# A change to a kernel

A Trainium2 kernel in Tile. Each change is traced through the code before it is run; then its result is given, and at the end why.

## The inputs

From the reference program:

~~~python
D_MODEL = 1024
BATCH = 1
SEQ = 1024
DEPTH = 2
DEC_BATCH = 1
DEC_SEQ = 64
PAST_LEN = 512
CHUNK = 64
EPS = 1e-6
SSD_HEADS = 16
SSD_HEAD_DIM = 64
SSD_INNER = SSD_HEADS * SSD_HEAD_DIM
SSD_GROUPS = 2
SSD_STATE = 128
SSD_CONV = 4
SSD_CONV_DIM = SSD_INNER + 2 * SSD_GROUPS * SSD_STATE
SC_WIDTH = 1024
SC_CONV = 3
AB_PROJ = SSD_INNER + SSD_CONV_DIM + SSD_HEADS + 3 * SC_WIDTH
AB_OUT = SSD_INNER + SC_WIDTH
LRU_WIDTH = 1024
LRU_HEADS = 4
LRU_BW = LRU_WIDTH // LRU_HEADS
LRU_CONV = 4
LRU_C = 8.0
D_FF = 2816
FFN_CONV = 3
kernel_name = "hybrid_ssd_shortconv_rglru_stream_step"
~~~

The reference program's inputs, by name, type and shape:

~~~text
x_prompt: float32 [1, 1024, 1024]
x_sample: float32 [1, 64, 1024]
state_ssd_conv: float32 [1, 3, 1536]
state_ssd: float32 [1, 16, 64, 128]
state_sconv: float32 [1, 2, 1024]
state_lru_conv: float32 [1, 3, 1024]
state_lru: float32 [1, 1024]
state_ffn_conv: float32 [2, 1, 2, 2816]
norm_mix: float32 [2, 1024]
norm_ffn: float32 [2, 1024]
norm_final: float32 [1024]
ab_w_in: float32 [1024, 5648]
ssd_conv_w: float32 [4, 1536]
ssd_conv_b: float32 [1536]
ssd_dt_bias: float32 [16]
ssd_a_log: float32 [16]
ssd_d: float32 [16]
ssd_norm: float32 [1024]
sc_conv_w: float32 [3, 1024]
sc_conv_b: float32 [1024]
ab_w_out: float32 [2048, 1024]
lru_w_in: float32 [1024, 2048]
lru_conv_w: float32 [4, 1024]
lru_conv_b: float32 [1024]
lru_wa: float32 [4, 256, 256]
lru_ba: float32 [4, 256]
lru_wx: float32 [4, 256, 256]
lru_bx: float32 [4, 256]
lru_lambda: float32 [1024]
lru_w_out: float32 [1024, 1024]
ffn_w_in: float32 [2, 1024, 5632]
ffn_conv_w: float32 [2, 3, 2816]
ffn_conv_b: float32 [2, 2816]
ffn_w_out: float32 [2, 2816, 1024]
~~~

## The kernel

This version passes the check below. Parts that the changes do not touch are left out, as marked.

~~~python
import numpy as np
import concourse.bacc as bacc
import concourse.bass as bass
import concourse.tile as tile
from concourse import mybir
from concourse.bass_utils import run_bass_kernel_spmd
F = mybir.dt.float32
R = mybir.dt.float32r
AF = mybir.ActivationFunctionType
OP = mybir.AluOpType
P = 128
D = 1024
KT = D // P
L = 1024
LS = 64
PAD = 4
S0 = L + PAD
T = S0 + LS
NB = 3
BL = T // NB
NCH = L // P
H = 16
FT = 22
EPS = 1e-6
CONVS = {"ssd": (12, 4), "sc": (8, 3), "lru": (8, 4), "ffn0": (FT, 3), "ffn1": (FT, 3)}
def columns():
    at, n = {}, 0
    for k in ("mix0", "mix1", "fn0", "fn1", "fin", "ssdn"):
        at[k] = n
        n += KT
# ... lines 31 to 34 left out
        at[k] = n
        n += c
    return at, n
AT, NPAR = columns()
def b3(t):
    return t[:, 0:T].rearrange("p (b n) -> p b n", b=NB)
def program(nc, tc, a, ctx):
    V, S, G, TE = nc.vector, nc.scalar, nc.gpsimd, nc.tensor
    const = ctx.enter_context(tc.tile_pool(name="const", bufs=1))
    sl = ctx.enter_context(tc.tile_pool(name="sl", bufs=1))
    wp = ctx.enter_context(tc.tile_pool(name="wp", bufs=1))
    sm = ctx.enter_context(tc.tile_pool(name="sm", bufs=1))
    pm = ctx.enter_context(tc.tile_pool(name="pm", bufs=2, space=bass.MemoryType.PSUM))
    pa = ctx.enter_context(tc.tile_pool(name="pa", bufs=2, space=bass.MemoryType.PSUM))
    dram = ctx.enter_context(tc.tile_pool(name="dram", bufs=1, space=bass.MemoryType.DRAM))
    n_of = {}
    def slot(tag, bufs, dt=F, cols=T):
        n_of[tag] = n_of.get(tag, 0) + 1
        return sl.tile([P, cols], dt, tag=tag, bufs=bufs, name=f"{tag}{n_of[tag]}")
    def xg(dt=R, cols=T):
        return slot("xg", 24, dt, cols)
    def xr(dt=F, cols=T):
        return xg(dt, cols)
    def ring(dt=F, cols=T):
        return slot("ring", 8, dt, cols)
    def wk(cols=T):
        return slot("wk", 5, F, cols)
    def conv_buffer():
        return slot("wk", 5, F, T + PAD)
    def small(shape, tag, bufs=1, dt=F):
        n_of[tag] = n_of.get(tag, 0) + 1
        return sm.tile(shape, dt, tag=tag, bufs=bufs, name=f"{tag}{n_of[tag]}")
    def psum():
        n_of["pm"] = n_of.get("pm", 0) + 1
        return pm.tile([P, NB, 512], F, tag="pm", name=f"pm{n_of['pm']}")
    def aux():
        n_of["pa"] = n_of.get("pa", 0) + 1
        return pa.tile([P, 4, P], F, tag="pa", name=f"pa{n_of['pa']}")
    def scratch(name, shape):
        return dram.tile(shape, F, name=name, tag=name)
    par = const.tile([P, NPAR], F, name="par")
    nc.scalar.dma_start(par, a["par"])
    idm = const.tile([P, 2, P], F, name="idm")
    nc.scalar.dma_start(idm, a["idm"])
    ident, tri = idm[:, 0], idm[:, 1]
    ones = const.tile([P, P], F, name="ones")
    G.memset(ones, 1.0)
    eps = const.tile([P, 1], F, name="eps")
    G.memset(eps, EPS)
    def col(key, i=0, n=1, rows=P):
        return par[0:rows, AT[key] + i:AT[key] + i + n]
    half = CONVS["ssd"][0] * (CONVS["ssd"][1] + 1)
    V.tensor_scalar_mul(col("ssd_w", 0, half), col("ssd_w", 0, half), 0.5)
    V.tensor_scalar_mul(col("ba", 0, 16), col("ba", 0, 16), 0.5)
    keep = {k: const.tile([P, n, 2, w - 1], F, name="keep_" + k) for k, (n, w) in CONVS.items()}
    keep_lru = const.tile([P, 8, 2], F, name="keep_lru")
    def weights(src):
        out = []
        n = n_of["w"] = n_of.get("w", 0) + 1
        raws = wp.tile([P, 1024], F, tag="raw", bufs=2, name=f"raw{n}")
        nc.sync.dma_start(raws, src)
        for i in range(2):
            n = n_of["w"] = n_of.get("w", 0) + 1
            raw = raws[:, i * 512:(i + 1) * 512]
            h = wp.tile([P, 512], R, tag="wh", bufs=6, name=f"wh{n}")
            l = wp.tile([P, 512], R, tag="wl", bufs=5, name=f"wl{n}")
            S.activation(h, raw, AF.Copy)
            V.tensor_sub(l, raw, h.bitcast(F))
            out.append((h, l))
        return out
    def piece(w, j):
        at = slice(j % 4 * P, (j % 4 + 1) * P)
        return w[j // 4][0][:, at], w[j // 4][1][:, at]
    between, ticks = [], {"n": 0}
    def step():
        if between:
            try:
                next(between[0])
            except StopIteration:
                between.pop(0)
    def tick():
        ticks["n"] += 1
        if ticks["n"] % 2 == 0 or len(between) > 1:
            step()
    def rest():
        while between:
            step()
    def product(ps, terms):
        n = len(terms) * 3
        i = 0
        for (wh, wl), (xh, xl) in terms:
            for w, x in ((wh, xh), (wl, xh), (wh, xl)):
                for b in range(NB):
                    TE.matmul(ps[:, b, 0:BL], w, x[:, b * BL:(b + 1) * BL], start=i == 0, stop=i == n - 1)
                i += 1
            tick()
    ahead, split_last = {}, {}
    def prefetch(key):
        ahead[key] = weights(a[key[0]][key[1:]])
    def project(key, xs):
        if key not in ahead:
            prefetch(key)
        w = ahead.pop(key)
        ps = psum()
        product(ps, [(piece(w, k), xs[k]) for k in range(KT)])
        return ps[:, :, 0:BL]
    def split(src, make):
        h, l = make(R), make(R)
        S.activation(h, src, AF.Copy)
        V.tensor_sub(l, src, h.bitcast(F))
        return h, l
    def split_scaled(src, scale, make):
        h, l = make(R), make(R)
        S.activation(h, src, AF.Copy, scale=scale)
        split_last[0] = V.scalar_tensor_tensor(l, src, scale, h.bitcast(F), op0=OP.mult, op1=OP.subtract).ins
        return h, l
    def sum_square(ss, src, first, by=V):
        if first:
            S.activation(ss, src, AF.Square)
        else:
            sq = wk()
            S.activation(sq, src, AF.Square)
            by.tensor_add(ss, ss, sq)
    def rms(ss, width):
        v, r, out = wk(), wk(), ss
        for b in range(NB):
            at = slice(b * BL, (b + 1) * BL)
            ps = aux().rearrange("p a b -> p (a b)")[:, 0:BL]
            TE.matmul(ps, ones, ss[:, at], start=True, stop=True)
            rstd(ps, v[:, at], r[:, at], out[:, at], width)
        return out
    def rstd(sums, v, r, out, width):
        S.activation(r, sums, AF.Abs_reciprocal_sqrt, bias=eps, scale=1.0 / width)
        V.tensor_scalar(v, sums, 1.0 / width, EPS, op0=OP.mult, op1=OP.add)
        S.activation(out, r, AF.Square)
        V.scalar_tensor_tensor(out, out, -0.5, v, op0=OP.mult, op1=OP.mult)
        V.scalar_tensor_tensor(out, out, 1.5, r, op0=OP.add, op1=OP.mult)
    def history(cb, kind, i):
        n = CONVS[kind][1] - 1
        G.memset(cb[:, 0:PAD], 0.0)
        G.tensor_copy(cb[:, PAD + S0 - n:PAD + S0], col(kind + "_h", i * n, n))
    def conv(cb, kind, i, out):
        w = CONVS[kind][1]
        history(cb, kind, i)
        G.tensor_copy(keep[kind][:, i, 0], cb[:, PAD + L - w + 1:PAD + L])
        G.tensor_copy(keep[kind][:, i, 1], cb[:, PAD + T - w + 1:PAD + T])
        at = PAD - w + 1
        S.activation(out, cb[:, at:at + T], AF.Identity, bias=col(kind + "_b", i), scale=col(kind + "_w", i * w))
        for k in range(1, w):
            V.scalar_tensor_tensor(out, cb[:, at + k:at + k + T], col(kind + "_w", i * w + k), out, op0=OP.mult, op1=OP.add)
    def softplus(x, tmp1, tmp2):
        S.activation(tmp1, x, AF.Abs)
        V.tensor_scalar_min(tmp1, tmp1, 80.0)
        S.activation(tmp2, tmp1, AF.Exp, scale=-1.0)
# ... lines 189 to 194 left out
        S.activation(ln, tmp1, AF.Ln)
        V.scalar_tensor_tensor(tmp1, tmp1, -1.0, tmp2, op0=OP.add, op1=OP.subtract)
        V.tensor_sub(ln, ln, tmp1)
        V.scalar_tensor_tensor(x, x, 0.0, ln, op0=OP.max, op1=OP.add)
    def chunk(xs, ws, XR, done=None, order=range(KT)):
        for m in order:
            ps = psum()
            product(ps, [(piece(w, m), x) for w, x in zip(ws, xs)])
            V.tensor_add(b3(XR[m]), b3(XR[m]), ps[:, :, 0:BL])
            if done:
                done(m)
    class Next:
        def __init__(self, XR, key, make=None, spill=None):
            self.XR, self.key, self.xs, self.spill = XR, key, [], spill
        order = range(KT)
        def operands(self, m):
            self.xs.append(split_scaled(self.XR[m], col(self.key, m), xg))
        def __call__(self, m):
            self.operands(m)
            if self.spill is not None:
                nc.gpsimd.dma_start(self.spill[m], self.XR[m])
            if m == 0:
                self.ss = slot("ss", 2)
            sum_square(self.ss, self.XR[m], m == 0, G)
        def rs(self):
            return rms(self.ss, D)
    HK = KT // 2
    B = [slice(b * BL, (b + 1) * BL) for b in range(NB)]
    PLACE = {"b11": (0, 0), "b21": (0, 1), "b22": (0, 2), "t1": (1, 0), "t2": (1, 1), "t3": (1, 2), "t4": (2, 0), "k0": (2, 1), "k1": (2, 2)}
    class Pairs(Next):
        order = [m for k in range(HK) for m in (k, k + HK)]
        def operands(self, m):
            if m < HK:
                return
            x0, x1 = self.XR[m - HK], self.XR[m]
            w0, w1 = col(self.key, m - HK), col(self.key, m)
            ts, tu = wk(), wk()
            u, t4 = tu[:, B[0]], tu[:, B[1]]
            h, l = zip(*[(xg(), xg()) for _ in range(3)])
            def scaled(i, b, n, x, w, at):
                to = slice(b * BL, (b + n) * BL)
                S.activation(h[i][:, to], x[:, at], AF.Copy, scale=w)
                V.scalar_tensor_tensor(l[i][:, to], x[:, at], w, h[i][:, to].bitcast(F), op0=OP.mult, op1=OP.subtract)
            S.activation(u, x0[:, B[0]], AF.Copy, scale=w0)
            V.scalar_tensor_tensor(ts[:, B[0]], x0[:, B[1]], w0, u, op0=OP.mult, op1=OP.subtract)
            V.scalar_tensor_tensor(ts[:, B[1]], x1[:, B[1]], w1, ts[:, B[0]], op0=OP.mult, op1=OP.subtract)
            V.scalar_tensor_tensor(t4, x1[:, B[0]], w1, ts[:, B[1]], op0=OP.mult, op1=OP.subtract)
            V.tensor_sub(ts[:, B[2]], ts[:, B[1]], u)
            S.activation(h[2][:, B[0]], t4, AF.Copy)
            V.tensor_sub(l[2][:, B[0]], t4, h[2][:, B[0]].bitcast(F))
            scaled(2, 1, 1, x0, w0, B[2])
            scaled(2, 2, 1, x1, w1, B[2])
            S.activation(h[1], ts, AF.Copy)
            V.tensor_sub(l[1], ts, h[1].bitcast(F))
            scaled(0, 0, 1, x0, w0, B[0])
            scaled(0, 1, 2, x1, w1, slice(0, 2 * BL))
            self.xs.append((h, l))
        def part(self, name, k):
            i, b = PLACE[name]
            h, l = self.xs[k]
            return h[i][:, B[b]], l[i][:, B[b]]
    def seven_weights(key0, key1):
        out = []
        raws = []
        for key in (key0, key1):
            n = n_of["w"] = n_of.get("w", 0) + 1
            raw = wp.tile([P, 1024], F, tag="raw", bufs=2, name=f"raw{n}")
            nc.sync.dma_start(raw, a[key[0]][key[1:]])
            raws.append(raw)
        r0, r1 = raws
        lo, hi = slice(0, 512), slice(512, 1024)
        def ready(raw):
            h, l = ring(R, 1024), ring(R, 1024)
            S.activation(h, raw, AF.Copy)
            V.tensor_sub(l, raw, h.bitcast(F))
            out.append((h, l))
        ready(r1)
        V.tensor_add(r1[:, hi], r1[:, lo], r1[:, hi])
        V.tensor_sub(r1[:, lo], r0[:, lo], r1[:, lo])
        ready(r1)
        ready(r0)
        V.tensor_sub(r0[:, lo], r1[:, hi], r0[:, lo])
        V.tensor_sub(r0[:, hi], r0[:, hi], r0[:, lo])
        ready(r0)
        return out
    def seven(ws, X, put, plain):
        ta, tb = psum(), psum()
        pw, pv1, pv0 = ta[:, 0, 0:BL], ta[:, 1, 0:BL], ta[:, 2, 0:BL]
        px, py, pz = tb[:, 0, 0:BL], tb[:, 1, 0:BL], tb[:, 2, 0:BL]
        def mul(ps, terms, first=True):
            n = len(terms) * HK * 3
            i = 0
            for w, half, name in terms:
                for k in range(HK):
                    at = slice((half * HK + k) * P, (half * HK + k + 1) * P)
                    wh, wl = w[0][:, at], w[1][:, at]
                    xh, xl = X.part(name, k)
                    for wx, x in ((wh, xh), (wl, xh), (wh, xl)):
                        TE.matmul(ps, wx, x, start=first and i == 0, stop=i == n - 1, skip_group_check=True)
                        i += 1
        def held(ps):
            n = n_of["cp"] = n_of.get("cp", 0) + 1
            t = wp.tile([P, BL], F, tag="wh", bufs=6, name=f"cp{n}")
            S.activation(t, ps, AF.Copy)
            return t
        a2, s31, a1, s24 = ws
        mul(pw, [(a2, 1, "t4")])
        mul(pv1, [(a2, 0, "k0"), (a2, 1, "k1")])
        w = held(pw)
        mul(pz, [(s31, 1, "t1")])
        plain(1, pv1)
        mul(px, [(a1, 0, "b11")])
        p5 = held(pz)
        mul(pv0, [(a1, 0, "k0"), (a1, 1, "k1")])
        p1 = held(px)
        mul(py, [(a1, 1, "b21")])
        plain(0, pv0)
        mul(px, [(s24, 0, "t2")], False)
        put(0, 0, py, p1)
        mul(pz, [(s24, 1, "b22")], False)
        u2 = held(px)
        mul(px, [(s31, 0, "t3")], False)
        put(0, 1, pz, u2)
        put(1, 0, px, w)
        put(1, 1, px, p5)
    def chunks(n, produce, w_out, XR, done, after):
        tiles = {}
        def flush(i):
            ws = [weights(w_out[i]), weights(w_out[i + 1])]
            if i + 2 == n and after:
                after()
            use = [tiles.pop(i), tiles.pop(i + 1)]
            if i + 2 == n and not after:
                done(use, ws)
            else:
                chunk(use, ws, XR, *((done, done.order) if i + 2 == n else ()))
        for i in range(n):
            tiles[i] = produce(i)
            if i % 2 == 0 and 2 <= i < n - 2:
                flush(i - 2)
        flush(n - 4)
        flush(n - 2)
    w_in = "ab_in"
    xin, XGs = [], []
    for k in range(KT):
        t = xr()
        nc.sync.dma_start(t, a["x"][:, k])
        xin.append(t)
        XGs.append(split_scaled(t, col("mix0", k), xg))
        if k == 0:
            raw_dt = wp.tile([P, 512], F, tag="raw", bufs=2, name="raw_dt")[:, 0:3 * H * KT].rearrange("p (k n) -> p k n", k=KT)
            w_dt = wp.tile([P, 512], R, tag="wh", bufs=6, name="w_dt")[:, 0:3 * H * KT].rearrange("p (k n) -> p k n", k=KT)
            nc.sync.dma_start(raw_dt, a["w_dt"])
            S.activation(w_dt, raw_dt, AF.Copy)
            V.tensor_sub(w_dt[:, :, 2 * H:], raw_dt[:, :, 2 * H:], w_dt[:, :, 0:H].bitcast(F))
        if k == 2:
            prefetch((w_in, 5))
    ss = slot("ss", 2)
    with tc.issue_after(split_last[0]):
        for k in range(KT):
            sum_square(ss, xin[k], k == 0)
    ps = psum()
# ... lines 357 to 367 left out
    RS = rms(ss, D)
    at_d = scratch("at_d", [H, T])
    al_d = scratch("al_d", [H, NCH + 1])
    t1, t2, t3, At, Mk = ring(), ring(), ring(), ring(), ring()
# ... lines 372 to 387 left out
    V.tensor_tensor_scan(At[r16], Mk[r16], t1[r16], 0.0, op0=OP.mult, op1=OP.add)
# ... lines 389 to 398 left out
    def by_token():
        for _ in range(16):
            yield
        for src, dst in ((At, at_t), (dt16, dt_t)):
# ... lines 403 to 414 left out
        S.activation(cd, cd, AF.Exp)
    def silu_conv(i, ps, make):
        cb = conv_buffer()
        V.tensor_mul(b3(cb[:, PAD:]), ps, b3(RS))
# ... lines 419 to 424 left out
    def group_bc(g):
        bt = silu_conv(8 + g, project((w_in, 2 * g), XGs), xr)
        ct = silu_conv(10 + g, project((w_in, 1 + 2 * g), XGs), xr)
        return bt, ct
# ... lines 429 to 450 left out
    ssz = {}
    def heads(i, xs, zz):
        h0 = 2 * i
        Ra, Rb, Re = ring(), ring(), ring()
# ... lines 455 to 462 left out
        def by_head(t, n, c0, rows=P):
            return t[0:rows, c0:c0 + n, h0:h0 + 2].unsqueeze(3).to_broadcast([rows, n, 2, 64])
        def four(t):
            return t.rearrange("p c (h d) -> p c h d", h=2)
# ... lines 467 to 541 left out
        V.scalar_tensor_tensor(zz, zz, 0.5, xs, op0=OP.mult, op1=OP.mult)
# ... lines 543 to 556 left out
        S.activation(t, zz, AF.Tanh, scale=0.5)
        V.scalar_tensor_tensor(zz, t, 1.0, zz, op0=OP.add, op1=OP.mult)
# ... lines 559 to 561 left out
        ps = project((w_in, 20 + 3 * i), XGs)
# ... lines 563 to 566 left out
        ps = project((w_in, 21 + 3 * i), XGs)
        cb = conv_buffer()
# ... lines 569 to 571 left out
        ps = project((w_in, 22 + 3 * i), XGs)
# ... lines 573 to 580 left out
        xs = silu_conv(i, project((w_in, 4 + 2 * i), XGs), ring)
# ... lines 582 to 586 left out
    RS2 = {}
    def residual(src):
        out = []
        for m in Pairs.order:
            t = ring()
            nc.gpsimd.dma_start(t, src(m))
            out.append((m, t))
        return [t for _, t in sorted(out, key=lambda x: x[0])]
    XR = residual(lambda m: a["x"][:, m])
    def ab_tile(i):
        y = wk()
        if i < 8:
            nc.gpsimd.dma_start(y, ysc_d[i])
        else:
            nc.gpsimd.dma_start(y, yz_d[i - 8])
            V.scalar_tensor_tensor(y, y, col("ssdn", i - 8), RS2[0], op0=OP.mult, op1=OP.mult)
        if i == 6:
            rest()
            RS2[0] = rms(ssz[0], D)
        return split(y, xg)
    def ffn(layer, X, done, after):
        kind = f"ffn{layer}"
        h_d = scratch(f"h_d{layer}", [FT, P, T])
        RS = X.rs()
        two = slice(0, 2 * BL)
        def gate(p):
            cbs = [conv_buffer(), conv_buffer()]
            gs = []
            def put(m, b, ps, t):
                V.tensor_add(cbs[m][:, PAD + b * BL:PAD + (b + 1) * BL], ps, t)
                if b == 1:
                    cb = cbs[m][:, PAD:]
                    V.tensor_mul(cb[:, two], cb[:, two], RS[:, two])
                    g = wk()
                    conv(cbs[m], kind, 2 * p + m, g)
                    S.activation(g, g, AF.Gelu_apprx_tanh)
                    V.tensor_mul(g, g, RS)
                    gs.append(g)
            def plain(m, ps):
                V.tensor_mul(cbs[m][:, PAD + 2 * BL:PAD + T], ps, RS[:, B[2]])
            return put, plain, gs
        def up(p, gs):
            us = [wk(), wk()]
            def put(m, b, ps, t):
                V.tensor_add(us[m][:, B[b]], ps, t)
                if b == 1:
                    V.tensor_mul(us[m][:, two], us[m][:, two], gs[m][:, two])
                    nc.gpsimd.dma_start(h_d[2 * p + m], us[m])
            def plain(m, ps):
                V.tensor_mul(us[m][:, B[2]], ps, gs[m][:, B[2]])
            return put, plain
        groups = [(p, u) for p in range(FT // 2) for u in range(2)]
        def ready(g):
            p, u = g
            return seven_weights(*[("f_in", layer, 2 * (2 * p + m) + u) for m in range(2)])
        ws = X.first
        gs = None
        for n, (p, u) in enumerate(groups):
            nw = ready(groups[n + 1]) if n + 1 < len(groups) else None
            if u == 0:
                put, plain, gs = gate(p)
            else:
                put, plain = up(p, gs)
            seven(ws, X, put, plain)
            ws = nw
        XR = residual(lambda m: X.spill[m])
        done.XR = XR
        def h_tile(f):
            h = wk()
            nc.gpsimd.dma_start(h, h_d[f])
            return split(h, xg)
        chunks(FT, h_tile, a["f_out"][layer], XR, done, after)
        return XR
    def first_weights(X, layer):
        def make():
            X.first = seven_weights(("f_in", layer, 0), ("f_in", layer, 2))
        return make
    nxt = Pairs(XR, "fn0", spill=scratch("xa_d", [KT, P, T]))
    chunks(16, ab_tile, a["ab_out"], XR, nxt, first_weights(nxt, 0))
    x_d = scratch("x_d", [KT, P, T])
    last, nxt = nxt, Next(None, "mix1", spill=x_d)
    ffn(0, last, nxt, lambda: prefetch(("lru_in", 8)))
    XGs = nxt.xs
    sp = small([P, 8], "sp")
    u1, u2, u3 = small([P, 8], "u1"), small([P, 8], "u2"), small([P, 8], "u3")
    with tc.issue_after(split_last[0]):
        V.tensor_scalar_mul(sp, col("lam", 0, 8), -1.0)
    softplus.ln = u3
    softplus(sp, u1, u2)
# ... lines 676 to 679 left out
    state = {}
# ... lines 681 to 689 left out
            V.tensor_mul(b3(cb[:, PAD:]), ps, b3(state["rs"]))
# ... lines 691 to 699 left out
            V.tensor_mul(b3(g), ps, b3(state["rs"]))
# ... lines 701 to 703 left out
    def gates(hd, xb, sx, nx):
        ax = weights(a["lru_ax"][hd])
        def part(o):
            ps = psum()
            product(ps, [(piece(ax, 4 * k + o), sx[k]) for k in range(2)])
            return ps[:, :, 0:BL]
        us = []
# ... lines 711 to 717 left out
        gs = gate_tiles(hd)
# ... lines 719 to 748 left out
    XR = residual(lambda m: x_d[m])
    def c_tile(i):
        g = wk()
        nc.gpsimd.dma_start(g, hs_d[i])
        return split(g, xg)
    nxt = Pairs(XR, "fn1", spill=scratch("xb_d", [KT, P, T]))
    chunks(8, c_tile, a["lru_out"], XR, nxt, first_weights(nxt, 1))
    class Finish:
        XR = None
        def __call__(self, xs, ws):
            finish(xs, ws, self.XR)
    def finish(xs, ws, XR):
        ss = slot("ss", 2)
        RS = slot("ss", 2)
        blocks = [slice(b * BL, (b + 1) * BL) for b in range(NB)]
        sqs, ys = [xg(F) for _ in range(KT)], [xg(F) for _ in range(KT)]
        def accumulate(b, ms):
            at = blocks[b]
            ps = psum()
            for j, m in enumerate(ms):
                i = 0
                for w, (xh, xl) in zip(ws, xs):
                    wh, wl = piece(w, m)
                    for wx, x in ((wh, xh), (wl, xh), (wh, xl)):
                        TE.matmul(ps[:, j, 0:BL], wx, x[:, at], start=i == 0, stop=i == 5)
                        i += 1
            for j, m in enumerate(ms):
                V.tensor_add(XR[m][:, at], XR[m][:, at], ps[:, j, 0:BL])
                S.activation(sqs[m][:, at], XR[m][:, at], AF.Square)
                if b < NB - 1 and m:
                    G.tensor_add(ss[:, at], (ss if m > 1 else sqs[0])[:, at], sqs[m][:, at])
        def chain(b):
            at = blocks[b]
            pt = aux().rearrange("p a b -> p (a b)")[:, 0:BL]
            if b < NB - 1:
                TE.matmul(pt, ones, ss[:, at], start=True, stop=True)
            else:
                for m in range(KT):
                    TE.matmul(pt, ones, sqs[m][:, at], start=m == 0, stop=m == KT - 1)
            v, r = wk(), wk()
            rstd(pt, v[:, at], r[:, at], RS[:, at], D)
        def results(b):
            at = blocks[b]
            on_pool = (1, 4, 7) if b < NB - 1 else ()
            for m in on_pool:
                S.activation(ys[m][:, at], XR[m][:, at], AF.Copy, scale=col("fin", m))
            for m in range(KT):
                y = ys[m][:, at]
                if m in on_pool:
                    G.tensor_mul(y, y, RS[:, at])
                else:
                    V.scalar_tensor_tensor(y, XR[m][:, at], col("fin", m), RS[:, at], op0=OP.mult, op1=OP.mult)
                (nc.gpsimd if m in on_pool else nc.sync).dma_start(a["o_y"][:, m, at], y)
        thirds = (range(0, 3), range(3, 6), range(6, KT))
        for b in range(NB):
            for k, ms in enumerate(thirds):
                accumulate(b, ms)
                if b == 1 and k == 1:
                    chain(0)
        chain(1)
        results(0)
        chain(2)
        results(1)
        results(2)
# ... lines 813 to 816 left out
def tiles_of(w):
    m = w.shape[1] // P
    return np.ascontiguousarray(w.reshape(KT, P, m, P).transpose(2, 1, 0, 3).reshape(m, P, KT * P))
# ... lines 820 to 824 left out
def layout(x):
# ... lines 826 to 830 left out
    par = np.zeros((P, NPAR), np.float32)
    def put(key, v):
        v = np.asarray(v).reshape(v.shape[0], -1)
        par[0:v.shape[0], AT[key]:AT[key] + v.shape[1]] = v
    for key, v in (("mix0", x["norm_mix"][0]), ("mix1", x["norm_mix"][1]), ("fn0", x["norm_ffn"][0]), ("fn1", x["norm_ffn"][1]),
                   ("fin", x["norm_final"]), ("ssdn", x["ssd_norm"])):
        put(key, by_partition(v))
    for key, w, b, st in (("ssd", x["ssd_conv_w"], x["ssd_conv_b"], x["state_ssd_conv"][0]),
                          ("sc", x["sc_conv_w"], x["sc_conv_b"], x["state_sconv"][0]),
                          ("lru", x["lru_conv_w"], x["lru_conv_b"], x["state_lru_conv"][0]),
                          ("ffn0", x["ffn_conv_w"][0], x["ffn_conv_b"][0], x["state_ffn_conv"][0, 0]),
                          ("ffn1", x["ffn_conv_w"][1], x["ffn_conv_b"][1], x["state_ffn_conv"][1, 0])):
# ... lines 843 to 864 left out
    z, xs, bb, cc = tiles_of(w[:, 0:1024]), tiles_of(w[:, 1024:2048]), tiles_of(w[:, 2048:2304]), tiles_of(w[:, 2304:2560])
    gb, gc, sh = tiles_of(w[:, 2576:3600]), tiles_of(w[:, 3600:4624]), tiles_of(w[:, 4624:5648])
    parts.append(np.stack([bb, cc], 1).reshape(4, P, 1024))
    parts.append(np.stack([xs, z], 1).reshape(16, P, 1024))
    parts.append(np.stack([gc, sh, gb], 1).reshape(24, P, 1024))
    out["ab_in"] = np.concatenate(parts)
    wo = x["ab_w_out"].reshape(16, P, D)
    out["ab_out"] = np.concatenate([wo[8:], wo[:8]])
    out["lru_in"] = tiles_of(x["lru_w_in"])
    ax = np.stack([x["lru_wa"], x["lru_wx"]], 2).reshape(4, 2, P, 512)
    out["lru_ax"] = np.ascontiguousarray(ax.transpose(0, 2, 1, 3).reshape(4, P, 1024))
    out["lru_out"] = np.ascontiguousarray(x["lru_w_out"].reshape(8, P, D))
    fi = x["ffn_w_in"]
    out["f_in"] = np.stack([np.stack([tiles_of(fi[l][:, :2816]), tiles_of(fi[l][:, 2816:])], 1).reshape(2 * FT, P, 1024) for l in range(2)])
    out["f_out"] = np.ascontiguousarray(x["ffn_w_out"].reshape(2, FT, P, D))
    return out
OUTS = {"o_y": (P, KT, T), "o_p_ssd": (P, 8, P), "o_s_ssd": (P, 8, P), "o_lru": (P, 16)}
# ... lines 882 to 884 left out
    def states(name):
        s = r["o_" + name].reshape(P, 16, 64)
        return np.ascontiguousarray(s.transpose(1, 2, 0))[None]
# ... lines 888 to 892 left out
    kc, ks, kl, f0, f1 = (kept(k) for k in ("ssd", "sc", "lru", "ffn0", "ffn1"))
# ... lines 894 to 897 left out
def build(nc, arrays):
    from contextlib import ExitStack
    ap = {k: nc.dram_tensor(k, v.shape, F, kind="ExternalInput").ap() for k, v in arrays.items()}
    for k, s in OUTS.items():
        ap[k] = nc.dram_tensor(k, s, F, kind="ExternalOutput").ap()
    with tile.TileContext(nc) as tc, ExitStack() as ctx:
        program(nc, tc, ap, ctx)
# ... lines 905 to 911 left out
~~~

## The check

Each version is built for the chip and then run in the instruction-level simulator with its race detector on. The run must end, and the outputs must be finite and agree with the reference within bounds. A version can fail by a data race, a semaphore race, a deadlock, NaN or inf, wrong values, a read of memory that it has not written, or a refusal by the build. The simulator fills memory that was never written with NaN and refuses most reads of bytes that still belong to an earlier tile. Tile gives a tile its slot at its first write; tiles of one tag take their slots in the order in which the code first writes them, while other ready work may be reordered; a deadlock over slots is found when the kernel is built.

## Change 1, to the kernel above

~~~diff
--- before.py
+++ after.py
@@ -18,6 +18,8 @@
 T = S0 + LS
 NB = 3
 BL = T // NB
+SB = 428
+RB = T - 2 * SB
 NCH = L // P
 H = 16
 FT = 22
@@ -50,11 +52,16 @@
     n_of = {}
     def slot(tag, bufs, dt=F, cols=T):
         n_of[tag] = n_of.get(tag, 0) + 1
-        return sl.tile([P, cols], dt, tag=tag, bufs=bufs, name=f"{tag}{n_of[tag]}")
-    def xg(dt=R, cols=T):
-        return slot("xg", 24, dt, cols)
+        full = 3 * SB if tag == "x2" else cols
+        return sl.tile([P, full], dt, tag=tag, bufs=bufs, name=f"{tag}{n_of[tag]}")[:, 0:cols]
+    def x0(dt=R, cols=T):
+        return slot("x0", 8, dt, cols)
+    def x1(dt=R, cols=T):
+        return slot("x1", 8, dt, cols)
+    def x2(dt=R, cols=T):
+        return slot("x2", 8, dt, cols)
     def xr(dt=F, cols=T):
-        return xg(dt, cols)
+        return x2(dt, cols)
     def ring(dt=F, cols=T):
         return slot("ring", 8, dt, cols)
     def wk(cols=T):
@@ -96,8 +103,8 @@
         for i in range(2):
             n = n_of["w"] = n_of.get("w", 0) + 1
             raw = raws[:, i * 512:(i + 1) * 512]
-            h = wp.tile([P, 512], R, tag="wh", bufs=6, name=f"wh{n}")
-            l = wp.tile([P, 512], R, tag="wl", bufs=5, name=f"wl{n}")
+            h = wp.tile([P, 512], R, tag="wh", bufs=4, name=f"wh{n}")
+            l = wp.tile([P, 512], R, tag="wl", bufs=4, name=f"wl{n}")
             S.activation(h, raw, AF.Copy)
             V.tensor_sub(l, raw, h.bitcast(F))
             out.append((h, l))
@@ -143,24 +150,26 @@
         S.activation(h, src, AF.Copy)
         V.tensor_sub(l, src, h.bitcast(F))
         return h, l
-    def split_scaled(src, scale, make):
-        h, l = make(R), make(R)
+    def split_scaled(src, scale):
+        h, l = x0(R), x1(R)
         S.activation(h, src, AF.Copy, scale=scale)
         split_last[0] = V.scalar_tensor_tensor(l, src, scale, h.bitcast(F), op0=OP.mult, op1=OP.subtract).ins
         return h, l
-    def sum_square(ss, src, first, by=V):
+    def sum_square(ss, src, first):
         if first:
             S.activation(ss, src, AF.Square)
         else:
             sq = wk()
             S.activation(sq, src, AF.Square)
-            by.tensor_add(ss, ss, sq)
-    def rms(ss, width):
-        v, r, out = wk(), wk(), ss
+            V.tensor_add(ss, ss, sq)
+    def rms(ss, width, more=None):
+        v, r, out = wk(), wk(), ss if more is None else more
         for b in range(NB):
             at = slice(b * BL, (b + 1) * BL)
             ps = aux().rearrange("p a b -> p (a b)")[:, 0:BL]
-            TE.matmul(ps, ones, ss[:, at], start=True, stop=True)
+            TE.matmul(ps, ones, ss[:, at], start=True, stop=more is None)
+            if more is not None:
+                TE.matmul(ps, ones, more[:, at], start=False, stop=True)
             rstd(ps, v[:, at], r[:, at], out[:, at], width)
         return out
     def rstd(sums, v, r, out, width):
@@ -196,154 +205,265 @@
         V.scalar_tensor_tensor(tmp1, tmp1, -1.0, tmp2, op0=OP.add, op1=OP.subtract)
         V.tensor_sub(ln, ln, tmp1)
         V.scalar_tensor_tensor(x, x, 0.0, ln, op0=OP.max, op1=OP.add)
-    def chunk(xs, ws, XR, done=None, order=range(KT)):
-        for m in order:
-            ps = psum()
-            product(ps, [(piece(w, m), x) for w, x in zip(ws, xs)])
-            V.tensor_add(b3(XR[m]), b3(XR[m]), ps[:, :, 0:BL])
-            if done:
-                done(m)
     class Next:
-        def __init__(self, XR, key, make=None, spill=None):
+        order = range(KT)
+        ss = None
+        def __init__(self, XR, key, spill=None):
             self.XR, self.key, self.xs, self.spill = XR, key, [], spill
-        order = range(KT)
         def operands(self, m):
-            self.xs.append(split_scaled(self.XR[m], col(self.key, m), xg))
+            self.xs.append(split_scaled(self.XR[m], col(self.key, m)))
         def __call__(self, m):
             self.operands(m)
             if self.spill is not None:
                 nc.gpsimd.dma_start(self.spill[m], self.XR[m])
-            if m == 0:
-                self.ss = slot("ss", 2)
-            sum_square(self.ss, self.XR[m], m == 0, G)
+            if self.ss is None:
+                self.ss, self.n = [slot("ss", 2), slot("ss", 2)], 0
+            if self.n < 2:
+                S.activation(self.ss[self.n], self.XR[m], AF.Square)
+            else:
+                sq = wk()
+                S.activation(sq, self.XR[m], AF.Square)
+                nc.gpsimd.dma_start(self.ss[self.n % 2], sq, accum_op=OP.add)
+            self.n += 1
         def rs(self):
-            return rms(self.ss, D)
+            return rms(self.ss[0], D, self.ss[1])
     HK = KT // 2
-    B = [slice(b * BL, (b + 1) * BL) for b in range(NB)]
-    PLACE = {"b11": (0, 0), "b21": (0, 1), "b22": (0, 2), "t1": (1, 0), "t2": (1, 1), "t3": (1, 2), "t4": (2, 0), "k0": (2, 1), "k1": (2, 2)}
+    B = [slice(0, SB), slice(SB, 2 * SB), slice(2 * SB, T)]
+    PLACE = {"b21": (0, B[0]), "b22": (0, B[1]), "k1": (0, B[2]), "t3": (1, B[0]), "t4": (1, B[1]), "k0": (1, B[2]),
+             "t1": (2, B[0]), "t2": (2, B[1]), "b11": (2, slice(2 * SB, 3 * SB))}
     class Pairs(Next):
         order = [m for k in range(HK) for m in (k, k + HK)]
         def operands(self, m):
             if m < HK:
                 return
-            x0, x1 = self.XR[m - HK], self.XR[m]
+            r0, r1 = self.XR[m - HK], self.XR[m]
             w0, w1 = col(self.key, m - HK), col(self.key, m)
-            ts, tu = wk(), wk()
-            u, t4 = tu[:, B[0]], tu[:, B[1]]
-            h, l = zip(*[(xg(), xg()) for _ in range(3)])
-            def scaled(i, b, n, x, w, at):
-                to = slice(b * BL, (b + n) * BL)
+            both = slice(0, 2 * SB)
+            ta, tb = wk(), wk()
+            t1, t2, t3, t4 = ta[:, B[0]], ta[:, B[1]], tb[:, B[0]], tb[:, B[1]]
+            h, l = zip(*[(x(R), x(R)) for x in (x0, x1, lambda dt: x2(dt, 3 * SB))])
+            def scaled(i, to, x, w, at):
                 S.activation(h[i][:, to], x[:, at], AF.Copy, scale=w)
                 V.scalar_tensor_tensor(l[i][:, to], x[:, at], w, h[i][:, to].bitcast(F), op0=OP.mult, op1=OP.subtract)
-            S.activation(u, x0[:, B[0]], AF.Copy, scale=w0)
-            V.scalar_tensor_tensor(ts[:, B[0]], x0[:, B[1]], w0, u, op0=OP.mult, op1=OP.subtract)
-            V.scalar_tensor_tensor(ts[:, B[1]], x1[:, B[1]], w1, ts[:, B[0]], op0=OP.mult, op1=OP.subtract)
-            V.scalar_tensor_tensor(t4, x1[:, B[0]], w1, ts[:, B[1]], op0=OP.mult, op1=OP.subtract)
-            V.tensor_sub(ts[:, B[2]], ts[:, B[1]], u)
-            S.activation(h[2][:, B[0]], t4, AF.Copy)
-            V.tensor_sub(l[2][:, B[0]], t4, h[2][:, B[0]].bitcast(F))
-            scaled(2, 1, 1, x0, w0, B[2])
-            scaled(2, 2, 1, x1, w1, B[2])
-            S.activation(h[1], ts, AF.Copy)
-            V.tensor_sub(l[1], ts, h[1].bitcast(F))
-            scaled(0, 0, 1, x0, w0, B[0])
-            scaled(0, 1, 2, x1, w1, slice(0, 2 * BL))
+            def plain(i, t):
+                S.activation(h[i][:, both], t[:, both], AF.Copy)
+                V.tensor_sub(l[i][:, both], t[:, both], h[i][:, both].bitcast(F))
+            scaled(0, slice(0, T), r1, w1, slice(0, T))
+            S.activation(t4, r0[:, B[0]], AF.Copy, scale=w0)
+            V.scalar_tensor_tensor(t1, r0[:, B[1]], w0, t4, op0=OP.mult, op1=OP.subtract)
+            V.scalar_tensor_tensor(t2, r1[:, B[1]], w1, t1, op0=OP.mult, op1=OP.subtract)
+            V.tensor_sub(t3, t2, t4)
+            V.scalar_tensor_tensor(t4, r1[:, B[0]], w1, t2, op0=OP.mult, op1=OP.subtract)
+            scaled(1, B[2], r0, w0, B[2])
+            scaled(2, slice(2 * SB, 3 * SB), r0, w0, B[0])
+            plain(2, ta)
+            plain(1, tb)
             self.xs.append((h, l))
+            if len(self.xs) > 1:
+                self.first.step()
         def part(self, name, k):
-            i, b = PLACE[name]
+            i, at = PLACE[name]
             h, l = self.xs[k]
-            return h[i][:, B[b]], l[i][:, B[b]]
-    def seven_weights(key0, key1):
-        out = []
-        raws = []
-        for key in (key0, key1):
-            n = n_of["w"] = n_of.get("w", 0) + 1
-            raw = wp.tile([P, 1024], F, tag="raw", bufs=2, name=f"raw{n}")
-            nc.sync.dma_start(raw, a[key[0]][key[1:]])
-            raws.append(raw)
-        r0, r1 = raws
-        lo, hi = slice(0, 512), slice(512, 1024)
-        def ready(raw):
-            h, l = ring(R, 1024), ring(R, 1024)
-            S.activation(h, raw, AF.Copy)
-            V.tensor_sub(l, raw, h.bitcast(F))
-            out.append((h, l))
-        ready(r1)
-        V.tensor_add(r1[:, hi], r1[:, lo], r1[:, hi])
-        V.tensor_sub(r1[:, lo], r0[:, lo], r1[:, lo])
-        ready(r1)
-        ready(r0)
-        V.tensor_sub(r0[:, lo], r1[:, hi], r0[:, lo])
-        V.tensor_sub(r0[:, hi], r0[:, hi], r0[:, lo])
-        ready(r0)
-        return out
-    def seven(ws, X, put, plain):
+            return h[i][:, at], l[i][:, at]
+    class Ready:
+        def __init__(self, key0, key1, swap=False):
+            self.w, self.swap = {}, swap
+            self.raws = []
+            for key in (key0, key1):
+                n = n_of["w"] = n_of.get("w", 0) + 1
+                raw = wp.tile([P, 1024], F, tag="raw", bufs=2, name=f"raw{n}")
+                nc.sync.dma_start(raw, a[key[0]][key[1:]])
+                self.raws.append(raw)
+            self.steps = self.make()
+        def step(self):
+            next(self.steps, None)
+        def make(self):
+            r0, r1 = self.raws
+            lo, hi = slice(0, 512), slice(512, 1024)
+            def place(name):
+                self.w[name] = ring(R, 1024), ring(R, 1024)
+            def ready(name, raw):
+                h, l = self.w[name]
+                S.activation(h, raw, AF.Copy)
+                V.tensor_sub(l, raw, h.bitcast(F))
+            place("a2")
+            ready("a2", r1)
+            V.tensor_add(r1[:, hi], r1[:, lo], r1[:, hi])
+            V.tensor_sub(r1[:, lo], r0[:, lo], r1[:, lo])
+            yield
+            place("a1")
+            ready("a1", r0)
+            V.tensor_sub(r0[:, lo], r1[:, hi], r0[:, lo])
+            V.tensor_sub(r0[:, hi], r0[:, hi], r0[:, lo])
+            yield
+            place("s24")
+            place("s31")
+            last = [("s24", r0), ("s31", r1)]
+            if self.swap:
+                last.reverse()
+            ready(*last[0])
+            yield
+            ready(*last[1])
+            yield
+    def seven(ws, X, put, plain, end, nxt, mode="mid", rs=None):
         ta, tb = psum(), psum()
-        pw, pv1, pv0 = ta[:, 0, 0:BL], ta[:, 1, 0:BL], ta[:, 2, 0:BL]
-        px, py, pz = tb[:, 0, 0:BL], tb[:, 1, 0:BL], tb[:, 2, 0:BL]
-        def mul(ps, terms, first=True):
-            n = len(terms) * HK * 3
-            i = 0
-            for w, half, name in terms:
-                for k in range(HK):
-                    at = slice((half * HK + k) * P, (half * HK + k + 1) * P)
-                    wh, wl = w[0][:, at], w[1][:, at]
-                    xh, xl = X.part(name, k)
-                    for wx, x in ((wh, xh), (wl, xh), (wh, xl)):
-                        TE.matmul(ps, wx, x, start=first and i == 0, stop=i == n - 1, skip_group_check=True)
-                        i += 1
+        pw, v1, v0 = ta[:, 0, 0:SB], ta[:, 1, 0:RB], ta[:, 2, 0:RB]
+        px, py, pz = tb[:, 0, 0:SB], tb[:, 1, 0:SB], tb[:, 2, 0:SB]
+        def mul(ps, w, half, name, start=True, ks=range(HK)):
+            for k in ks:
+                at = slice((half * HK + k) * P, (half * HK + k + 1) * P)
+                wh, wl = ws.w[w][0][:, at], ws.w[w][1][:, at]
+                xh, xl = X.part(name, k)
+                for i, (wx, x) in enumerate(((wh, xh), (wl, xh), (wh, xl))):
+                    TE.matmul(ps, wx, x, start=start and k == 0 and i == 0, stop=k == HK - 1 and i == 2, skip_group_check=True)
         def held(ps):
             n = n_of["cp"] = n_of.get("cp", 0) + 1
-            t = wp.tile([P, BL], F, tag="wh", bufs=6, name=f"cp{n}")
+            t = wp.tile([P, 512], F, tag="wh", bufs=4, name=f"cp{n}")[:, 0:SB]
             S.activation(t, ps, AF.Copy)
             return t
-        a2, s31, a1, s24 = ws
-        mul(pw, [(a2, 1, "t4")])
-        mul(pv1, [(a2, 0, "k0"), (a2, 1, "k1")])
-        w = held(pw)
-        mul(pz, [(s31, 1, "t1")])
-        plain(1, pv1)
-        mul(px, [(a1, 0, "b11")])
-        p5 = held(pz)
-        mul(pv0, [(a1, 0, "k0"), (a1, 1, "k1")])
-        p1 = held(px)
-        mul(py, [(a1, 1, "b21")])
-        plain(0, pv0)
-        mul(px, [(s24, 0, "t2")], False)
-        put(0, 0, py, p1)
-        mul(pz, [(s24, 1, "b22")], False)
-        u2 = held(px)
-        mul(px, [(s31, 0, "t3")], False)
+        def V1():
+            mul(v1, "a2", 0, "k0")
+            mul(v1, "a2", 1, "k1", False)
+        def V0():
+            mul(v0, "a1", 0, "k0")
+            mul(v0, "a1", 1, "k1", False)
+        def W():
+            mul(pw, "a2", 1, "t4")
+        def Z1():
+            mul(pz, "s31", 1, "t1")
+        def Z2():
+            mul(pz, "s24", 1, "b22", False)
+        def X1():
+            mul(px, "a1", 0, "b11")
+        def X2():
+            mul(px, "s24", 0, "t2", False)
+        def X3():
+            mul(px, "s31", 0, "t3", False)
+        def Y():
+            mul(py, "a1", 1, "b21")
+        step = nxt.step if nxt is not None else lambda: None
+        if mode == "mid":
+            W()
+            V1()
+            w = held(pw)
+            Z1()
+            plain(1, v1)
+            step()
+            X1()
+            p5 = held(pz)
+            V0()
+            p1 = held(px)
+            X2()
+            Y()
+            plain(0, v0)
+            u2 = held(px)
+            step()
+            put(0, 0, py, p1)
+            Z2()
+        elif mode == "first":
+            ws.step()
+            Y()
+            mul(v1, "a2", 1, "k1")
+            mul(v0, "a1", 1, "k1")
+            ws.step()
+            for k in range(HK):
+                mul(px, "a1", 0, "b11", True, [k])
+                mul(pz, "s31", 1, "t1", True, [k])
+                mul(pw, "a2", 1, "t4", True, [k])
+                mul(v1, "a2", 0, "k0", False, [k])
+                mul(v0, "a1", 0, "k0", False, [k])
+            p1 = held(px)
+            p5 = held(pz)
+            w = held(pw)
+            rs()
+            plain(1, v1)
+            step()
+            X2()
+            plain(0, v0)
+            u2 = held(px)
+            put(0, 0, py, p1)
+            step()
+            Z2()
+        else:
+            Z1()
+            X1()
+            p5 = held(pz)
+            W()
+            p1 = held(px)
+            X2()
+            w = held(pw)
+            V1()
+            u2 = held(px)
+            V0()
+            plain(1, v1)
+            Y()
+            plain(0, v0)
+            put(0, 0, py, p1)
+            Z2()
+        step()
+        X3()
         put(0, 1, pz, u2)
         put(1, 0, px, w)
         put(1, 1, px, p5)
-    def chunks(n, produce, w_out, XR, done, after):
-        tiles = {}
-        def flush(i):
-            ws = [weights(w_out[i]), weights(w_out[i + 1])]
-            if i + 2 == n and after:
+        step()
+        end(0)
+        end(1)
+    def out_weights(w_out, i, n, half):
+        out = []
+        for q in range(0, n, 2):
+            raw = wp.tile([P, 1024], F, tag="raw", bufs=2, name=f"rawo{n_of.setdefault('w', 0)}")
+            n_of["w"] += 1
+            for j in range(2):
+                nc.sync.dma_start(raw[:, j * 512:(j + 1) * 512], w_out[i + q + j, :, half * 512:(half + 1) * 512])
+            for j in range(2):
+                k = n_of["w"] = n_of["w"] + 1
+                h = wp.tile([P, 512], R, tag="wh", bufs=4, name=f"wh{k}")
+                l = wp.tile([P, 512], R, tag="wl", bufs=4, name=f"wl{k}")
+                S.activation(h, raw[:, j * 512:(j + 1) * 512], AF.Copy)
+                V.tensor_sub(l, raw[:, j * 512:(j + 1) * 512], h.bitcast(F))
+                out.append((h, l))
+        return out
+    def chunks(sizes, produce, w_out, XR, done, after, order=range(KT)):
+        n, tiles = sum(sizes), []
+        order = list(order)
+        def until(i):
+            while len(tiles) < min(i, n):
+                tiles.append(produce(len(tiles)))
+        i = 0
+        for size in sizes:
+            last = i + size == n
+            until(i + size + 1)
+            if last and isinstance(done, Finish):
+                ws = [out_weights(w_out, i, size, half) for half in range(2)]
+                done(tiles[i:], list(zip(*ws)))
+                return
+            ws = out_weights(w_out, i, size, 0)
+            if last:
                 after()
-            use = [tiles.pop(i), tiles.pop(i + 1)]
-            if i + 2 == n and not after:
-                done(use, ws)
-            else:
-                chunk(use, ws, XR, *((done, done.order) if i + 2 == n else ()))
-        for i in range(n):
-            tiles[i] = produce(i)
-            if i % 2 == 0 and 2 <= i < n - 2:
-                flush(i - 2)
-        flush(n - 4)
-        flush(n - 2)
+            for p, m in enumerate(order):
+                if p == KT // 2:
+                    ws = out_weights(w_out, i, size, 1)
+                ps = psum()
+                at = slice(p % 4 * P, (p % 4 + 1) * P)
+                product(ps, [((h[:, at], l[:, at]), x) for (h, l), x in zip(ws, tiles[i:i + size])])
+                V.tensor_add(b3(XR[m]), b3(XR[m]), ps[:, :, 0:BL])
+                if last:
+                    done(m)
+            i += size
+    class Finish:
+        XR = None
+        def __call__(self, xs, ws):
+            finish(xs, ws, self.XR)
     w_in = "ab_in"
     xin, XGs = [], []
     for k in range(KT):
         t = xr()
         nc.sync.dma_start(t, a["x"][:, k])
         xin.append(t)
-        XGs.append(split_scaled(t, col("mix0", k), xg))
+        XGs.append(split_scaled(t, col("mix0", k)))
         if k == 0:
             raw_dt = wp.tile([P, 512], F, tag="raw", bufs=2, name="raw_dt")[:, 0:3 * H * KT].rearrange("p (k n) -> p k n", k=KT)
-            w_dt = wp.tile([P, 512], R, tag="wh", bufs=6, name="w_dt")[:, 0:3 * H * KT].rearrange("p (k n) -> p k n", k=KT)
+            w_dt = wp.tile([P, 512], R, tag="wh", bufs=4, name="w_dt")[:, 0:3 * H * KT].rearrange("p (k n) -> p k n", k=KT)
             nc.sync.dma_start(raw_dt, a["w_dt"])
             S.activation(w_dt, raw_dt, AF.Copy)
             V.tensor_sub(w_dt[:, :, 2 * H:], raw_dt[:, :, 2 * H:], w_dt[:, :, 0:H].bitcast(F))
@@ -603,68 +723,71 @@
         if i == 6:
             rest()
             RS2[0] = rms(ssz[0], D)
-        return split(y, xg)
+        return split(y, x1 if i < 14 else x2)
     def ffn(layer, X, done, after):
         kind = f"ffn{layer}"
         h_d = scratch(f"h_d{layer}", [FT, P, T])
-        RS = X.rs()
-        two = slice(0, 2 * BL)
+        two = slice(0, 2 * SB)
+        state = {}
+        def rs():
+            state["rs"] = X.rs()
         def gate(p):
             cbs = [conv_buffer(), conv_buffer()]
             gs = []
             def put(m, b, ps, t):
-                V.tensor_add(cbs[m][:, PAD + b * BL:PAD + (b + 1) * BL], ps, t)
-                if b == 1:
-                    cb = cbs[m][:, PAD:]
-                    V.tensor_mul(cb[:, two], cb[:, two], RS[:, two])
-                    g = wk()
-                    conv(cbs[m], kind, 2 * p + m, g)
-                    S.activation(g, g, AF.Gelu_apprx_tanh)
-                    V.tensor_mul(g, g, RS)
-                    gs.append(g)
+                V.tensor_add(cbs[m][:, PAD + b * SB:PAD + (b + 1) * SB], ps, t)
+            def end(m):
+                RS = state["rs"]
+                cb = cbs[m][:, PAD:]
+                V.tensor_mul(cb[:, two], cb[:, two], RS[:, two])
+                g = wk()
+                conv(cbs[m], kind, 2 * p + m, g)
+                S.activation(g, g, AF.Gelu_apprx_tanh)
+                V.tensor_mul(g, g, RS)
+                gs.append(g)
             def plain(m, ps):
-                V.tensor_mul(cbs[m][:, PAD + 2 * BL:PAD + T], ps, RS[:, B[2]])
-            return put, plain, gs
+                V.tensor_mul(cbs[m][:, PAD + 2 * SB:PAD + T], ps, state["rs"][:, B[2]])
+            return (put, plain, end), gs
         def up(p, gs):
             us = [wk(), wk()]
             def put(m, b, ps, t):
                 V.tensor_add(us[m][:, B[b]], ps, t)
-                if b == 1:
-                    V.tensor_mul(us[m][:, two], us[m][:, two], gs[m][:, two])
-                    nc.gpsimd.dma_start(h_d[2 * p + m], us[m])
+            def end(m):
+                V.tensor_mul(us[m][:, two], us[m][:, two], gs[m][:, two])
+                nc.gpsimd.dma_start(h_d[2 * p + m], us[m])
             def plain(m, ps):
                 V.tensor_mul(us[m][:, B[2]], ps, gs[m][:, B[2]])
-            return put, plain
+            return put, plain, end
         groups = [(p, u) for p in range(FT // 2) for u in range(2)]
         def ready(g):
             p, u = g
-            return seven_weights(*[("f_in", layer, 2 * (2 * p + m) + u) for m in range(2)])
+            return Ready(*[("f_in", layer, 2 * (2 * p + m) + u) for m in range(2)])
         ws = X.first
         gs = None
         for n, (p, u) in enumerate(groups):
             nw = ready(groups[n + 1]) if n + 1 < len(groups) else None
             if u == 0:
-                put, plain, gs = gate(p)
+                todo, gs = gate(p)
             else:
-                put, plain = up(p, gs)
-            seven(ws, X, put, plain)
+                todo = up(p, gs)
+            seven(ws, X, *todo, nw, "first" if n == 0 else "last" if nw is None else "mid", rs)
             ws = nw
         XR = residual(lambda m: X.spill[m])
         done.XR = XR
         def h_tile(f):
-            h = wk()
+            h = slot("ss", 2) if f == 1 else wk()
             nc.gpsimd.dma_start(h, h_d[f])
-            return split(h, xg)
-        chunks(FT, h_tile, a["f_out"][layer], XR, done, after)
+            return split(h, x2)
+        chunks([2] * (FT // 2), h_tile, a["f_out"][layer], XR, done, after)
         return XR
     def first_weights(X, layer):
         def make():
-            X.first = seven_weights(("f_in", layer, 0), ("f_in", layer, 2))
+            X.first = Ready(("f_in", layer, 0), ("f_in", layer, 2), True)
         return make
-    nxt = Pairs(XR, "fn0", spill=scratch("xa_d", [KT, P, T]))
-    chunks(16, ab_tile, a["ab_out"], XR, nxt, first_weights(nxt, 0))
+    nxt = Pairs(XR, "fn0", scratch("xa_d", [KT, P, T]))
+    chunks([2] * 6 + [4], ab_tile, a["ab_out"], XR, nxt, first_weights(nxt, 0), Pairs.order)
     x_d = scratch("x_d", [KT, P, T])
-    last, nxt = nxt, Next(None, "mix1", spill=x_d)
+    last, nxt = nxt, Next(None, "mix1", x_d)
     ffn(0, last, nxt, lambda: prefetch(("lru_in", 8)))
     XGs = nxt.xs
     sp = small([P, 8], "sp")
@@ -750,18 +873,14 @@
     def c_tile(i):
         g = wk()
         nc.gpsimd.dma_start(g, hs_d[i])
-        return split(g, xg)
-    nxt = Pairs(XR, "fn1", spill=scratch("xb_d", [KT, P, T]))
-    chunks(8, c_tile, a["lru_out"], XR, nxt, first_weights(nxt, 1))
-    class Finish:
-        XR = None
-        def __call__(self, xs, ws):
-            finish(xs, ws, self.XR)
+        return split(g, x1 if i < 6 else x2)
+    nxt = Pairs(XR, "fn1", scratch("xb_d", [KT, P, T]))
+    chunks([2, 2, 4], c_tile, a["lru_out"], XR, nxt, first_weights(nxt, 1), Pairs.order)
     def finish(xs, ws, XR):
         ss = slot("ss", 2)
         RS = slot("ss", 2)
         blocks = [slice(b * BL, (b + 1) * BL) for b in range(NB)]
-        sqs, ys = [xg(F) for _ in range(KT)], [xg(F) for _ in range(KT)]
+        sqs, ys = [x0(F) for _ in range(KT)], [x1(F) for _ in range(KT)]
         def accumulate(b, ms):
             at = blocks[b]
             ps = psum()
@@ -869,11 +988,14 @@
     parts.append(np.stack([gc, sh, gb], 1).reshape(24, P, 1024))
     out["ab_in"] = np.concatenate(parts)
     wo = x["ab_w_out"].reshape(16, P, D)
-    out["ab_out"] = np.concatenate([wo[8:], wo[:8]])
+    pairs = [m for k in range(KT // 2) for m in (k, k + KT // 2)]
+    def paired(w):
+        return np.ascontiguousarray(w.reshape(w.shape[0], P, KT, P)[:, :, pairs].reshape(w.shape))
+    out["ab_out"] = paired(np.concatenate([wo[8:], wo[:8]]))
     out["lru_in"] = tiles_of(x["lru_w_in"])
     ax = np.stack([x["lru_wa"], x["lru_wx"]], 2).reshape(4, 2, P, 512)
     out["lru_ax"] = np.ascontiguousarray(ax.transpose(0, 2, 1, 3).reshape(4, P, 1024))
-    out["lru_out"] = np.ascontiguousarray(x["lru_w_out"].reshape(8, P, D))
+    out["lru_out"] = paired(x["lru_w_out"].reshape(8, P, D))
     fi = x["ffn_w_in"]
     out["f_in"] = np.stack([np.stack([tiles_of(fi[l][:, :2816]), tiles_of(fi[l][:, 2816:])], 1).reshape(2 * FT, P, 1024) for l in range(2)])
     out["f_out"] = np.ascontiguousarray(x["ffn_w_out"].reshape(2, FT, P, D))
~~~

### Trace

1. The diff, in order.
   - Constants: `SB = 428`, `RB = 1092 - 856 = 236`.
   - Pools: the 24-slot tag `xg` becomes `x0`, `x1` and `x2`, 8 slots each, with `x2` slots 1284 columns wide. `wh` goes from 6 to 4 slots and `wl` from 5 to 4.
   - `split_scaled` is tied to `x0`/`x1`. `rms` gains a second sum tile.
   - `Next` keeps two `ss` tiles and accumulates squares by a gpsimd DMA.
   - `Pairs.operands` uses new blocks and calls `self.first.step()`.
   - `seven_weights` becomes the generator class `Ready` (tags `raw` and `ring`). `seven` gets three modes.
   - `out_weights` loads half of the output columns at a time (tags `raw`, `wh`, `wl`). `chunks` takes sizes and an order.
   - `ab_tile`, `c_tile` and `h_tile` change their tags. `ffn` is adapted. The host permutes `ab_out` and `lru_out` by `pairs`.

2. Space. The `x2` tag grows by 8 × (5136 − 4368) = 6144 bytes per partition. The `wh`/`wl` tags shrink by 3 × 2048 = 6144 bytes. `held` now asks for 512 columns in `wh`, the size that tag already has. The sum is unchanged, so space gives no refusal.

3. PSUM shapes. `pw`, `px`, `py` and `pz` are 428 fp32 wide and `v1`, `v0` are 236, each in its own 512-column row of `[P, NB, 512]`. The Trainium skill's PSUM page limits one matmul to one 2 KiB bank, that is 512 fp32. `px` and `pz` accumulate across `mul` calls with `start=False`, each after a start in that same bank. In mode "first", `v1` starts with k1 at k == 0 and later adds k0. These close.

4. Blocks in `Pairs`. Here t1 = w0·r0[B1] − u, t2 = w1·r1[B1] − t1, and t4 first holds u. `V.tensor_sub(t3, t2, t4)` reads u before t4 is overwritten by w1·r1[B0] − t2. `h[0]` is all of r1; `h[1]` is t3, t4 and the rest of r0; `h[2]` is t1, t2 and r0[B0] at columns 856 to 1284. Every range named by `PLACE` is written, which settles unwritten reads in this part.

5. The accumulating DMA. `nc.gpsimd.dma_start(self.ss[self.n % 2], sq, accum_op=OP.add)` is on gpsimd, the only issuer that the DMA page allows for accumulation. That page also warns that two accumulates to the same bytes must be separated by a semaphore wait. Both name the same tile, so Tile records the write-after-write and adds the wait. The first two squares write `ss[0]` and `ss[1]` outright. No unordered access remains here.

6. `x2` in the last `ab_out` chunk, of size 4. Tiles 14 and 15 hold four `x2` slots until the p = 7 product. Pairs 0 and 1 take the other four. Pair 2 (at p = 5) must wait for tile 14. Does p = 6 or 7 need pair 2's operands? Those products read `tiles` and `ws`, and add into `XR[3]` and `XR[7]`; they can be scheduled ahead of the waiting work. This tag alone makes no cycle.

7. `raw`, with `bufs=2`, in that same chunk. The order of first writes:
   - `ws = out_weights(w_out, i, size, 0)` with size 4 runs q = 0 and 2, giving two `raw` tiles, both slots. They are freed once split into four `wh` and four `wl`.
   - `after()` builds `Ready(("f_in", layer, 0), ("f_in", layer, 2), True)`. Its `__init__` DMAs r0 and r1 into `raw`, again both slots.
   - At p == 4, `ws = out_weights(w_out, i, size, 1)` writes two further `raw` tiles, so one of r0 and r1 must be released first.
   
   The question is when r0 and r1 are released.

8. The readers of r0 and r1. `operands` calls `self.first.step()` once `len(self.xs) > 1`.
   - Pair 1 (m = 5, p = 3) runs a2 from r1, then modifies r1.
   - Pair 2 (m = 6, p = 5) runs a1 from r0, then modifies r0 using r1.
   - Pair 3 (m = 7, p = 7) runs `ready("s31", r1)`, because `swap` reverses `last`.
   - The first `ws.step()` in `seven` runs `ready("s24", r0)`.
   
   So r1 stays held through s31 and r0 through s24. Code position alone does not block, since Tile may bring ready work forward; the slots those steps need decide it.

9. `ring`, with 8 slots. `XR = residual(...)` fills all eight with `XR[0]` to `XR[7]`, in the order 0, 4, 1, 5, 2, 6, 3, 7. At size 4 the products for p = 0 to 3 finish `XR[0]`, `XR[4]`, `XR[1]` and `XR[5]`; pairs 0 and 1 then read, square and spill them. That frees four slots. `place("a2")` takes two and `place("a1")` two. Both are still read by `seven`, after the chunk, so they are not released. Writing s31's h and l therefore needs slots from `XR[2]`, `XR[6]`, `XR[3]` or `XR[7]`.

10. Closing the loop. `XR[2]` is released only after `V.tensor_add(b3(XR[m]), b3(XR[m]), ps...)` for m = 2, which is p = 4, and after pair 2's operands, which also need p = 5. Those products read the weights of half 1, since `if p == KT // 2` replaces `ws` at p = 4. The half-1 weights come by `S.activation(h, raw...)` from a `raw` tile that needs r0 or r1 released. r1's release needs s31, r0's needs s24, both need `ring` slots, and those need p = 4. Each waits on the next for ever.

11. Could the order of first writes break the cycle? Half 1's `raw` tiles would have to take slots before r0 and r1, but tiles of one tag are first written in code order, and `after()` stands before the loop over `order`. Can s31 use another `ring` slot? The count is eight: four for a2 and a1, four for the unfinished XR tiles. None is spare. The `lru_out` chunk, with sizes `[2, 2, 4]`, repeats the pattern.

12. Remaining places. `ss` in `h_tile` for f == 1 reuses the slot of `ss[0]`, whose last reader is `rms`. The host `pairs` permutation matches `Pairs.order` by position p, and `f_out` uses plain order for both, so the values agree. Bodies left out, such as `xb_tiles`, may use the renamed makers; that cannot be seen.

13. Weighing. The slot cycle between `raw` and `ring` holds on every schedule and is met when the kernel is built, before any run. Nothing printed fails earlier. The forecast is that the build would find a deadlock over slots in the last `ab_out` chunk.

Verdict before the run: it deadlocks (chance of passing: 5 in 100).

### Result

The version deadlocked.

~~~text
DeadlockException: Deadlock detected!
Tile rawo176_6910 (needed by I-6911, InstDMACopy from kernel.py::417) is waiting for a slot of tag 'raw' of pool 'wp' (bufs=2); all of that tag's slots are held by raw175_6688, raw176_6690.
Tile ring77_7150 (needed by I-7152, InstActivation from kernel.py::287) is waiting for a slot of tag 'ring' of pool 'sl' (bufs=8); all of that tag's slots are held by ring67_5414, ring68_5416, ring69_5418, ring70_5420, ring71_6900, ring72_6901, ring73_7035, ring74_7036.
If the tiles on a line above must be live at the same time, raise bufs= for their tag or give some of them another tag.
  line 1030, in kernel: build(nc, arrays)
  line 1025, in build: with tile.TileContext(nc) as tc, ExitStack() as ctx:
~~~

## Trying a fix

Steps 7 to 10 found this. rawo176 is half 1's first `raw` tile; raw175 and raw176 are r0 and r1. ring77 is s31's h, behind XR[2], XR[6], XR[3], XR[7] (ring67 to ring70) and a2, a1 (ring71 to ring74). Half 1 must take `raw` first.

~~~diff
--- before.py
+++ after.py
@@ -439,13 +439,13 @@
                 return
             ws = out_weights(w_out, i, size, 0)
-            if last:
-                after()
             for p, m in enumerate(order):
-                if p == KT // 2:
-                    ws = out_weights(w_out, i, size, 1)
                 ps = psum()
                 at = slice(p % 4 * P, (p % 4 + 1) * P)
                 product(ps, [((h[:, at], l[:, at]), x) for (h, l), x in zip(ws, tiles[i:i + size])])
                 V.tensor_add(b3(XR[m]), b3(XR[m]), ps[:, :, 0:BL])
+                if p == KT // 2 - 1:
+                    ws = out_weights(w_out, i, size, 1)
+                    if last:
+                        after()
                 if last:
                     done(m)
~~~

Half 1's `raw` tiles now precede r0 and r1 and need only the `wh`/`wl` slots that products 0 to 3 free. `after()` still precedes `done(5)`, the first caller of `self.first.step()`. Products 4 to 7 then run without `ring` slots, tiles 12 to 15 free `x1` and `x2`, and pairs 2 and 3 release XR for s31 and s24. Slot totals do not change. A race or value fault that the failed build hid remains the main risk. Chance of passing: 81 in 100.

The patched version passed the check.

The pass confirms that the patch cures the slot cycle; the patched version was not run on a chip. "Half 1 must take `raw` first" is too strong: a third `raw` slot or a separate tag, where space allowed, would break the cycle too. The patch gives up requesting r0, r1 and the `lru_in` prefetch before the first four products. `lru_out` uses the same patched loop, so no other place needs mending.

## Why change 1 failed

The rule that decides the case comes from the stated check: tiles of one tag are first written in code order, so a first write that stands later cannot take a slot of that tag before one that stands earlier.

Before the change, `weights(w_out[i])` and `weights(w_out[i + 1])` were both called in full ahead of `after()`. No output weights then needed `raw` behind the prefetched tiles.

On a chip. The build stops while the instructions are being ordered, so no program exists and nothing reaches a chip.

The trace in hindsight. The forecast was right. Steps 7 to 10 decided it and hold, with the eight `ring` slots counted as the message lists them.

The result bears out step 11: the order of first writes in this version did not break the cycle. Step 12 left `xb_tiles` and other unprinted bodies open; the patched version leaves them as they are and passes, so they do not fail the check. Step 11's claim that the `lru_out` chunk repeats the pattern was not tested alone; the patched loop serves that chunk as well. The pass shows no second fault behind the first.

To carry over. When a weight load is divided and a prefetch from the same tag stands between the halves, list what must happen before the prefetched tiles are released. Check whether any of it waits, directly or through another tag's slots, on work that needs the second half.
